# Transformer blocks with gated convolution, memory, causal and grouped attention, and feed-forward

A Trainium2 kernel in raw Bass, and a series of changes to it. Each change is traced through the code, then its result is given.

The kernel keeps the residual `x` on chip as eight tiles of 128 by 512 and streams weight units through `SLOTS = 4` slots. ACT copies each weight unit and each activation tile it multiplies to a high part, Pool and DVE subtract to get the low parts, and PE forms three products per tile into the PSUM banks `acc`. ACT and DVE drain those banks and, with PE, run the norms, the depthwise convolution and the softmax, while Pool scales the probabilities. Each engine runs its own instruction stream, and counted semaphores such as `unit_hi`, `split_lo`, `acc_free` and `at_pt` order them. DVE and ACT also keep a `Tally` each, by which they wait for their own earlier instructions.

## The inputs

The reference program's inputs, by name, type and shape:

~~~text
x: float32 [1, 512, 1024]
mem: float32 [1, 256, 1024]
g_mix: float32 [2, 1024]
w_in_a: float32 [1, 1024, 1792]
b_glu: float32 [1, 1536]
w_dw_a: float32 [1, 31, 768]
b_dw_a: float32 [1, 768]
ln_g: float32 [1, 768]
ln_b: float32 [1, 768]
g_kv: float32 [1024]
w_kvf: float32 [1024, 1548]
b_f: float32 [12]
w_in_b: float32 [1, 1024, 1024]
g_mem: float32 [1024]
w_mem_kv: float32 [2, 1024, 512]
w_out: float32 [2, 1024, 1024]
g_ffn: float32 [2, 1024]
w_up: float32 [2, 1024, 5632]
w_dw_f: float32 [2, 3, 5632]
b_dw_f: float32 [2, 5632]
w_down: float32 [2, 2816, 1024]
g_final: float32 [1024]
w_in_2: float32 [2, 1024, 2816]
w_out_2: float32 [2, 1024, 1024]
pre_g_2: float32 [2, 1024]
post_g_2: float32 [2, 1024]
ln_a_g_2: float32 [2, 512]
ln_a_b_2: float32 [2, 512]
spatial_w_2: float32 [2, 8, 128, 128]
spatial_b_2: float32 [2, 8, 128]
q_norm_g_2: float32 [2, 64]
k_norm_g_2: float32 [2, 64]
~~~

## The kernel

This version passes the check below. Parts that the changes do not touch are left out, as marked.

~~~python
from contextlib import ExitStack
import concourse.bass as bass
from concourse import mybir
P = 128
T = 512
TM = 256
D = 1024
KT = D // P
HD = 64
MIX = 768
MT = MIX // P
CW = 31
PE_TAPS = 8
DVE_TAPS = CW - PE_TAPS
ROOT_BITS = float(0x5F3759DF)
DFF = 2816
FT = DFF // P
QT = T // P
UNIT = KT * P
SLOTS = 4
AHEAD = SLOTS - 1
N_FOX = 12
N_MEM = 4
N_GQA = 8
DA = 512
AT = DA // P
RMS_EPS = 1e-6
LN_EPS = 1e-5
EPS_2 = 1e-6
NEG = -1e30
UP_UNITS = 2 * FT
DOWN_PER_TILE = 3
DOWN_UNITS = DOWN_PER_TILE * KT
U_GLU = 0
U_QM0 = U_GLU + 2 * MT
U_MEM = U_QM0 + 2
# ... lines 37 to 39 left out
U_KVF = U_DN0 + DOWN_UNITS
U_Q = U_KVF + 2 * MT + 1
# ... lines 42 to 47 left out
UNITS = U_IN2 + 2 * L2_UNITS
def accs_before(u):
    n = u
    for first in (U_DN0, U_DN1):
        inside = min(max(u - first, 0), DOWN_UNITS)
        n -= inside - inside // DOWN_PER_TILE
    return n
PARAMS = {}
# ... lines 56 to 66 left out
N_PARAMS = _place_params()
class Tally:
    def __init__(self, sem, engine):
        self.sem, self.engine, self.n, self.at = sem, engine, 0, 0
    def did(self, ins):
        self.n += 1
        ins.then_inc(self.sem, 1)
        return ins
    def wait(self):
        self.engine.wait_ge(self.sem, self.at + self.n)
    def link(self, ins):
        self.did(ins)
        self.wait()
def two_blocks(nc, wstream, xT, memT, params, consts, rope, wsT, sbT, out):
    f32, f32r, bf16 = mybir.dt.float32, mybir.dt.float32r, mybir.dt.bfloat16
    i32 = mybir.dt.int32
    ALU = mybir.AluOpType
    ACT = mybir.ActivationFunctionType
    AX = mybir.AxisListType
    MUL, ADD, SUB = ALU.mult, ALU.add, ALU.subtract
    ctx = ExitStack()
    with ctx:
# ... lines 89 to 129 left out
        def region():
            at = [h0]
            def take(name, shape, dt=f32):
                n = 4
                for m in shape[1:]:
                    n *= m
                t = put(name, shape, dt, at[0])
                at[0] += (n + 31) // 32 * 32
                assert at[0] <= h0 + 2 * FT * T * 4
                return t
            return take
# ... lines 141 to 143 left out
        headsel = cst[:, 4 * P:4 * P + 2]
        def col(name, k=0):
            return par[:, PARAMS[name] + k:PARAMS[name] + k + 1]
        take = region()
# ... lines 148 to 150 left out
        memx = take("memx", [P, KT, TM])
        mem_hi = take("mem_hi", [P, KT, TM], f32r)
        mem_lo = take("mem_lo", [P, KT, TM], f32r)
        glu = take("glu", [P, MT, T + CW - 1])
        conv = take("conv", [P, MT, T])
        qm0 = take("qm0", [P, 2, T])
        mem_kv0 = take("mem_kv0", [P, 4, TM])
        vm0 = take("vm0", [P, 2, TM])
        pt0 = [take(f"pt0_{i}", [P, 2, T]) for i in range(2)]
        sqm = [take(f"sqm{i}", [P, TM]) for i in range(2)]
        sqm_sum = take("sqm_sum", [P, TM])
        rstd_m = take("rstd_m", [P, TM])
        gate = [take(f"gate{i}", [P, T]) for i in range(2)]
        x_norm = [take(f"x_norm{i}", [P, T]) for i in range(2)]
        diag = take("diag", [P, PE_TAPS, P])
        chain = [take(f"chain{i}", [P, T]) for i in range(2)]
        take = region()
        qf = take("qf", [P, MT, T])
        kf = take("kf", [P, MT, T])
        vst = [take(f"vst{i}", [P, T]) for i in range(2)]
        vf = take("vf", [P, QT, MIX])
        qm1 = take("qm1", [P, 2, T])
        vm1 = take("vm1", [P, 2, TM])
        pt1 = [take(f"pt1_{i}", [P, QT, T]) for i in range(2)]
        fl = [take(f"fl{i}", [P, T]) for i in range(4)]
        take = region()
        qk = take("qk", [P, 5, T])
        vch = take("vch", [P, T])
        vtok = take("vtok", [P, QT, P])
        va = take("va", [P, AT, T])
        ua = take("ua", [P, AT, T])
# ... lines 182 to 190 left out
        def o_sb(m):
            return pt2[m // QT][:, m % QT, :]
        bank = [ctx.enter_context(nc.psum_tensor(f"bank{i}", [P, T], f32)) for i in range(8)]
# ... lines 194 to 199 left out
        def sem(name):
            return ctx.enter_context(nc.semaphore(name))
# ... lines 202 to 244 left out
        at_pt = sem("at_pt")
        at_o = sem("at_o")
        f_act = sem("f_act")
        f_done = sem("f_done")
        tap_mid = sem("tap_mid")
        tap0 = sem("tap0")
        taps = sem("taps")
        silu_g = sem("silu_g")
        h_mul = sem("h_mul")
        h_hi = sem("h_hi")
        h_lo = sem("h_lo")
        q_sq = sem("q_sq")
        q_gain = sem("q_gain")
        rot_up = sem("rot_up")
        rope_ok = sem("rope_ok")
        q_ok = sem("q_ok")
        ga_silu = sem("ga_silu")
        gb_silu = sem("gb_silu")
        ua_ok = sem("ua_ok")
        tok_up = sem("tok_up")
        tok_down = sem("tok_down")
        z_up = sem("z_up")
        ya_ok = sem("ya_ok")
        yb_ok = sem("yb_ok")
        out_done = sem("out_done")
        class Attention:
            pass
        attentions = []
        def attention(name, heads, causal, q_of, k_of, v_of, pt, keys, gates, tile0, read):
            a = Attention()
            a.name, a.heads, a.causal, a.pt, a.keys, a.gates, a.tile0 = name, heads, causal, pt, keys, gates, tile0
            a.q_of, a.k_of, a.v_of = q_of, k_of, v_of
            a.n = heads * QT
            a.i0 = sum(b.n for b in attentions)
            a.p0 = sum(b.heads // 2 for b in attentions)
            a.read = read
            attentions.append(a)
            return a
        def half(h):
            return slice(HD * (h % 2), HD * (h % 2) + HD)
        def mem_attention(name, qm, kv, vm, pt, read):
            return attention(
                name, N_MEM, False,
                lambda h, qt: qm[half(h), h // 2, qt * P:(qt + 1) * P],
                lambda h, nk: kv[half(h), h // 2, 0:nk],
                lambda h, kt: vm[:, kt, h * HD:(h + 1) * HD], pt, TM, None, MT, read)
        (SP_A, SP_YA, SP_F0, SP_KV, SP_Q, SP_YF, SP_F1, SP_C0, SP_YC0, SP_C1, SP_YC1) = range(11)
        att_m0 = mem_attention("m0", qm0, mem_kv0, vm0, pt0, lambda p: (split_lo, KT * SP_YA + MT + p + 1))
        att_f = attention(
            "fox", N_FOX, True,
            lambda h, qt: qf[half(h), h // 2, qt * P:(qt + 1) * P],
            lambda h, nk: kf[half(h), h // 2, 0:nk],
            lambda h, kt: vf[:, kt, h * HD:(h + 1) * HD], pt1, T, fl[3], 0,
            lambda p: (split_lo, KT * SP_YF + p + 1))
        att_m1 = mem_attention("m1", qm1, mem_kv1, vm1, pt1, lambda p: (split_lo, KT * SP_YF + MT + p + 1))
        att_g = [attention(
            f"gqa{l}", N_GQA, False,
            lambda h, qt: qk[half(h), h // 2, qt * P:(qt + 1) * P],
            lambda h, nk: qk[half(h), 4, 0:nk],
            lambda h, kt: vtok[:, kt, HD * (h % 2):HD * (h % 2) + HD], pt2, T, None, AT,
            lambda p, l=l: (yb_ok, AT * l + p + 1)) for l in range(2)]
        def keys_of(a, qt):
            return (qt + 1) * P if a.causal else a.keys
        NORMS = [("x", KT, D, RMS_EPS), ("mem", KT, D, RMS_EPS), ("ln", MT, MIX, LN_EPS), ("f0", KT, D, RMS_EPS),
# ... lines 309 to 316 left out
        STATS = ["x", "mem", "ln", "f0", "b", "f1", "fin", "pre0", "qk0", "ln0", "post0", "pre1", "qk1", "ln1", "post1"]
# ... lines 318 to 349 left out
        def _(pool):
            def low(s, u):
                pool.wait_ge(unit_hi, u + 1)
                nc.gpsimd.tensor_tensor(w_lo[s][:].rearrange("p k c -> p (k c)"), raw[s][:],
                                        w_hi[s][:].rearrange("p k c -> p (k c)").bitcast(f32),
                                        SUB).then_inc(unit_lo, 1)
            def scale_probs(a):
                for i in range(a.n):
                    nk = keys_of(a, i % QT)
                    b = a.i0 + i
                    pool.wait_ge(at_inv, b + 1)
                    nc.gpsimd.tensor_scalar(prob[b % 3][:, 0:nk], prob[b % 3][:, 0:nk], rinv[:, b % 4:b % 4 + 1],
                                            1.0, MUL, MUL).then_inc(at_p, 1)
            def lows(first, end):
                n = (end - first) // SLOTS
                if n >= 2:
# ... lines 366 to 382 left out
        def _(act):
            A = nc.scalar.activation
            own = Tally(act_did, act)
            def high(u, g=0):
                s = u % SLOTS
                if u >= SLOTS:
                    act.wait_ge(unit_used, g * SLOTS + (u - SLOTS + 1))
                act.wait_ge(unit_in[s], g * 16 + (u // SLOTS + 1) * 16)
                A(w_hi[s][:].rearrange("p k c -> p (k c)"), raw[s][:], ACT.Copy).then_inc(unit_hi, 1)
            def high_for(step):
                u = step + AHEAD
                if u < UNITS:
                    high(u)
            def split(no, gain, source, ready=None):
                for k in range(KT):
                    if ready is not None:
                        ready(k)
                    kw = {} if gain is None else {"scale": col(gain, k)}
                    A(xs_hi[:, k, :], source(k), ACT.Copy, **kw).then_inc(split_hi, 1)
            def square(name, k, source):
                base = norm_at[name][1]
                if base + k >= 2:
                    act.wait_ge(sq_added, base + k - 1)
                A(sq[(base + k) % 2][:], source, ACT.Square).then_inc(squared, 1)
            def residual(first, name):
                for m in range(KT):
                    high_for(first + m)
                    act.wait_ge(acc_free, accs_before(first + m) + 1)
                    square(name, m, x[:, m, :])
            def attend(a, hook):
                pairs = a.heads // 2
                for i in range(a.n + 6):
                    if i < a.n:
                        nk = keys_of(a, i % QT)
                        b = a.i0 + i
                        act.wait_ge(at_max, b + 1)
                        if b >= 3:
                            act.wait_ge(at_t, b - 2)
                        A(prob[b % 3][:, 0:nk], b_s[b % 4][:, 0:nk], ACT.Exp, bias=nmax[:, b % 4:b % 4 + 1],
                          accum_out=rsum[:, b % 4:b % 4 + 1]).then_inc(at_exp, 1)
                    if i >= 13 and (i - 13) % 8 == 0 and (i - 13) // 8 < pairs:
                        hook((i - 13) // 8)
            def out_high(a):
                def hook(p):
                    act.wait_ge(at_o, 2 * (a.p0 + p) + 2)
                    A(xs_hi[:, a.tile0 + p, :], b_o[(a.p0 + p) % 2][:], ACT.Copy).then_inc(split_hi, 1)
                return hook
            def values_down(no, dst, src_bank):
                act.wait_ge(vt_up, no + 1)
                A(dst, src_bank, ACT.Copy).then_inc(vt_down, 1)
            def ffn(l, up, dn, name):
                acc0 = accs_before(up)
                pairs0 = l * FT
                w0, b0 = PARAMS[f"w_dw_f{l}"], PARAMS[f"b_dw_f{l}"]
                with act.Fori(0, FT // 2) as g:
                    for j in range(2):
# ... lines 439 to 443 left out
                        for e, (src, dst) in enumerate(((u_g, t_g), (u_v, t_v))):
                            act.wait_ge(acc_free, g * 4 + (acc0 + 2 * j + e + 1))
                            if e == 0:
                                act.wait_ge(h_lo, n + (l + 1))
                            ch = pair + e * FT
                            A(dst[:], src[:, 2:T + 2], ACT.Identity, scale=par[:, bass.ds(ch * 3 + (w0 + 2), 1)],
                              bias=par[:, bass.ds(ch + b0, 1)]).then_inc(tap0, 1)
                        act.wait_ge(taps, n * 2 + 1)
                        A(t_g[:], t_g[:], ACT.Silu).then_inc(silu_g, 1)
                        act.wait_ge(h_mul, n + 1)
                        A(hid_hi[:, pair, :], t_g[:], ACT.Copy).then_inc(h_hi, 1)
                for m in range(KT):
                    for c in range(DOWN_PER_TILE):
                        high_for(dn + m * DOWN_PER_TILE + c)
                    act.wait_ge(acc_free, accs_before(dn) + m + 1)
                    square(name, m, x[:, m, :])
            act.wait_ge(params_in, 16)
            for k in range(KT):
                if k % 4 == 0:
                    act.wait_ge(x_in[k // 4], 16)
                square("x", k, x[:, k, :])
                if k in (1, 3, 5):
                    high(k // 2)
            for k in range(KT):
                act.wait_ge(x_normed, k + 1)
                A(xs_hi[:, k, :], x_norm[k % 2][:], ACT.Copy).then_inc(split_hi, 1)
            act.wait_ge(consts_in, 16)
            A(ident_b[:], ident, ACT.Copy).then_inc(consts_b, 1)
            A(mask_b[:], mask, ACT.Copy).then_inc(consts_b, 1)
            def conv_share(t):
                act.wait_ge(conv_up, t + 1)
                A(conv[:, t, :], b_s[2 + t % 2][:], ACT.Identity, bias=col("b_dw_a", t)).then_inc(conv_down, 1)
            for t in range(MT):
                high_for(2 * t)
                act.wait_ge(unit_used, 2 * t + 1)
                A(glu[:, t, CW - 1:], acc[0][:], ACT.Identity, bias=col("b_glu", t)).then_inc(acc_free, 1)
                if t:
                    conv_share(t - 1)
# ... lines 482 to 486 left out
                if t >= 2:
                    act.wait_ge(glu_ok, t - 1)
                A(gate[t % 2][:], acc[1][:], ACT.Sigmoid, bias=col("b_glu", MT + t)).then_inc(acc_free, 1)
                if t == 3:
                    act.wait_ge(mem_in, 16)
# ... lines 492 to 498 left out
            for j in range(2):
                high_for(U_QM0 + j)
                act.wait_ge(unit_used, U_QM0 + j + 1)
                A(qm0[:, j, :], acc[j % 2][:], ACT.Copy, scale=HD ** -0.5).then_inc(acc_free, 1)
                if j == 0:
                    conv_share(MT - 1)
            for j in range(8):
                high_for(U_MEM + j)
                act.wait_ge(unit_used, U_MEM + j + 1)
                dst = mem_kv0 if j < 4 else mem_kv1
                A(dst[:, j % 4, :], acc[j % 2][:, 0:TM], ACT.Copy).then_inc(acc_free, 1)
                if j == 4:
                    for t in range(MT):
                        act.wait_ge(s_cent, t + 1)
                        square("ln", t, conv[:, t, :])
            for t in range(2):
                values_down(VT_M0 + t, vm0[:, :, t * P:(t + 1) * P],
                            b_vt[t][:, 0:TM].rearrange("p (k c) -> p k c", c=P))
            for t in range(MT):
                act.wait_ge(s_norm, t + 1)
                own.link(A(conv[:, t, :], conv[:, t, :], ACT.Silu, scale=col("ln_g", t), bias=col("ln_b", t)))
                A(xs_hi[:, t, :], conv[:, t, :], ACT.Copy).then_inc(split_hi, 1)
            attend(att_m0, out_high(att_m0))
            residual(U_OUT0, "f0")
            split(SP_F0, "g_ffn0", lambda k: x[:, k, :])
            ffn(0, U_UP0, U_DN0, "b")
            split(SP_KV, "g_kv", lambda k: x[:, k, :])
            for j in range(2 * MT + 1):
                high_for(U_KVF + j)
                if MT <= j - 1 < 2 * MT:
                    t = j - 1 - MT
                    values_down(VT_F + t, vf[:, :, t * P:(t + 1) * P],
                                b_vt[t % 2][:].rearrange("p (q c) -> p q c", c=P))
            act.wait_ge(unit_used, U_Q)
            split(SP_Q, "g_mix1", lambda k: x[:, k, :])
            F = slice(0, N_FOX)
            act.wait_ge(acc_free, accs_before(U_Q))
            A(fl[1][F, :], fl[0][F, :], ACT.Abs, bias=par[F, PARAMS["b_f"]:PARAMS["b_f"] + 1]).then_inc(f_act, 1)
            act.wait_ge(f_act, 1)
# ... lines 538 to 550 left out
            for l in range(2):
                u0 = U_IN2 + l * L2_UNITS
                a0 = accs_before(u0)
                for k in range(KT):
                    act.wait_ge(x_new, KT * (X_FIN if l == 0 else X_C0) + k + 1)
                    if k == 0:
                        act.dma_start(ws_sb[:], wsT[:, l]).then_inc(l2_in, 16)
                        act.dma_start(sb_sb[:], sbT[:, l]).then_inc(l2_in, 16)
                        if l == 0:
                            act.dma_start(rope_sb[:], rope).then_inc(l2_in, 16)
                    A(xs_hi[:, k, :], x[:, k, :], ACT.Copy, scale=col(f"pre_g{l}", k)).then_inc(split_hi, 1)
                    square(f"pre{l}", k, x[:, k, :])
                for j in range(IN2_UNITS):
                    high_for(u0 + j)
                    act.wait_ge(acc_free, a0 + j + 1)
                    if j < 5:
                        A(sq_qk[:, j, :], qk[:, j, :], ACT.Square).then_inc(q_sq, 1)
                        A(qk[:, j, :], qk[:, j, :], ACT.Copy,
                          scale=col(f"qn{l}" if j < 4 else f"kn{l}")).then_inc(q_gain, 1)
                    if j == 9:
                        values_down(VT_C0 + l, vtok[:].rearrange("p q c -> p (q c)"), b_vt[0][:])
# ... lines 572 to 575 left out
                    if j == 15:
                        for t in range(AT):
                            act.wait_ge(s_norm, MT + AT * l + t + 1)
                            A(va[:, t, :], va[:, t, :], ACT.Identity, scale=col(f"lna_g{l}", t),
                              bias=col(f"lna_b{l}", t)).then_inc(s_act, 1)
                    if j in (17, 18):
                        for c in (2 * (j - 17), 2 * (j - 17) + 1):
# ... lines 583 to 588 left out
                for t in range(AT):
                    act.wait_ge(ya_ok, AT * l + t + 1)
                    if t == 0:
                        act.wait_ge(unit_used, u0 + IN2_UNITS)
                    A(xs_hi[:, t, :], ua[:, t, :], ACT.Copy).then_inc(split_hi, 1)
                def gated_high(p):
                    act.wait_ge(yb_ok, AT * l + p + 1)
                    A(xs_hi[:, AT + p, :], gb[:, p, :], ACT.Copy).then_inc(split_hi, 1)
                attend(att_g[l], gated_high)
                for m in range(KT):
                    high_for(u0 + IN2_UNITS + m)
                    act.wait_ge(acc_free, a0 + IN2_UNITS + m + 1)
                    square(f"post{l}", m, o_sb(m))
        @block.vector
        def _(dve):
            V = nc.vector
            own = Tally(dve_did, dve)
            def take_acc(u, a):
                dve.wait_ge(unit_used, u + 1)
                return acc[a % 2]
            def scaled(dst, u, width=T, by=None, factor=None):
                src = take_acc(u, accs_before(u))
                by = rstd if by is None else by
                p = dst.shape[0]
                if factor is None:
                    V.tensor_tensor(dst, src[0:p, 0:width], by[0:p, 0:width], MUL).then_inc(acc_free, 1)
                else:
                    V.scalar_tensor_tensor(out=dst, in0=src[0:p, 0:width], scalar=factor, in1=by[0:p, 0:width],
                                           op0=MUL, op1=MUL).then_inc(acc_free, 1)
            def split(no, gain, source, ready=None):
                for k in range(KT):
                    dve.wait_ge(split_hi, KT * no + k + 1)
                    kw = 1.0 if gain is None else col(gain, k)
                    V.scalar_tensor_tensor(out=xs_lo[:, k, :], in0=source(k), scalar=kw,
                                           in1=xs_hi[:, k, :].bitcast(f32), op0=MUL, op1=SUB).then_inc(split_lo, 1)
            def add_square(name, k, first_waits=True):
                base = norm_at[name][1]
                dve.wait_ge(squared, base + k + 1)
                src = sq[(base + k) % 2][:]
                if k == 0:
                    V.tensor_copy(sq_sum[:], src).then_inc(sq_added, 1)
                else:
                    dve.wait_ge(sq_added, base + k)
                    V.tensor_tensor(sq_sum[:], sq_sum[:], src, ADD).then_inc(sq_added, 1)
# ... lines 633 to 655 left out
            def spread(name, dst, width=T):
                dve.wait_ge(cast_up, cast_no[name] + 1)
                V.tensor_copy(dst[:, 0:width], b_cast[:, 0:width]).then_inc(cast_down, 1)
                dve.wait_ge(cast_down, cast_no[name] + 1)
            def residual(first, name):
                for m in range(KT):
                    u = first + m
                    src = take_acc(u, accs_before(u))
                    V.tensor_tensor(x[:, m, :], x[:, m, :], src[:], ADD).then_inc(acc_free, 1)
                    add_square(name, m)
            def attend(a, hook):
                pairs = a.heads // 2
                for i in range(a.n + 6):
                    if i < a.n:
                        nk = keys_of(a, i % QT)
                        b = a.i0 + i
                        dve.wait_ge(at_s, b + 1)
                        if b >= 4:
                            dve.wait_ge(at_exp, b - 3)
                        V.tensor_reduce(nmax[:, b % 4:b % 4 + 1], b_s[b % 4][:, 0:nk], AX.X, ALU.max,
                                        negate=True).then_inc(at_max, 1)
                    if 1 <= i <= a.n:
                        b = a.i0 + i - 1
                        dve.wait_ge(at_exp, b + 1)
                        if b >= 4:
                            dve.wait_ge(at_p, b - 3)
                        V.reciprocal(rinv[:, b % 4:b % 4 + 1], rsum[:, b % 4:b % 4 + 1]).then_inc(at_inv, 1)
                    if 2 <= i <= a.n + 1:
                        j = i - 2
                        h, qt = j // QT, j % QT
                        nt = keys_of(a, qt) // P
                        b = a.i0 + j
                        dve.wait_ge(at_t, b + 1)
                        if qt == 0 and h >= 2:
                            dve.wait_ge(at_o, 2 * a.p0 + h - 1)
                        V.tensor_copy(a.pt[h % 2][:, 0:nt, qt * P:(qt + 1) * P],
                                      b_t[b % 2][:, 0:nt * P].rearrange("p (k q) -> p k q", q=P)).then_inc(at_pt, 1)
                    if i >= 13 and (i - 13) % 8 == 0 and (i - 13) // 8 < pairs:
                        hook((i - 13) // 8)
            def out_low(a, no):
                def hook(p):
                    k = a.tile0 + p
                    dve.wait_ge(split_hi, KT * no + k + 1)
                    V.tensor_tensor(xs_lo[:, k, :], b_o[(a.p0 + p) % 2][:], xs_hi[:, k, :].bitcast(f32),
                                    SUB).then_inc(split_lo, 1)
                return hook
            def ffn(l, up, dn, name):
# ... lines 703 to 708 left out
                with dve.Fori(0, FT // 2) as g:
                    for j in range(2):
                        pair = g * 2 + j
                        n = g * 2 + (pairs0 + j)
                        for e, dst in enumerate((u_g, u_v)):
                            dve.wait_ge(unit_used, g * 4 + (up + 2 * j + e + 1))
                            V.tensor_tensor(dst[:, 2:T + 2], acc[(acc0 + e) % 2][:], rstd[:], MUL).then_inc(acc_free, 1)
                        for e, (src, dst) in enumerate(((u_g, t_g), (u_v, t_v))):
                            ch = pair + e * FT
                            dve.wait_ge(tap0, n * 2 + (e + 1))
                            V.scalar_tensor_tensor(out=dst[:], in0=src[:, 1:1 + T],
                                                   scalar=par[:, bass.ds(ch * 3 + (w0 + 1), 1)], in1=dst[:],
                                                   op0=MUL, op1=ADD).then_inc(tap_mid, 1)
                            dve.wait_ge(tap_mid, n * 2 + (e + 1))
                            V.scalar_tensor_tensor(out=dst[:], in0=src[:, 0:T],
                                                   scalar=par[:, bass.ds(ch * 3 + w0, 1)], in1=dst[:],
                                                   op0=MUL, op1=ADD).then_inc(taps, 1)
                        dve.wait_ge(taps, n * 2 + 2)
                        dve.wait_ge(silu_g, n + 1)
# ... lines 728 to 731 left out
                for m in range(KT):
                    dve.wait_ge(unit_used, dn + (m + 1) * DOWN_PER_TILE)
                    V.tensor_tensor(x[:, m, :], x[:, m, :], acc[(accs_before(dn) + m) % 2][:],
                                    ADD).then_inc(acc_free, 1)
                    add_square(name, m)
            def layer_norm(name, base, src, n):
                dve.wait_ge(sum_up, base[0] + 1)
                for t in range(n):
                    V.scalar_tensor_tensor(out=src[:, t, :], in0=b_vt[1][:], scalar=-1.0 / (n * P), in1=src[:, t, :],
                                           op0=MUL, op1=ADD).then_inc(s_cent, 1)
            def partial_sum(src, n, last):
                own.link(V.tensor_tensor(chan_sum[:], src[:, 0, :], src[:, 1, :], ADD))
                for t in range(2, n):
                    if t < n - 1:
                        own.link(V.tensor_tensor(chan_sum[:], chan_sum[:], src[:, t, :], ADD))
                    else:
                        V.tensor_tensor(chan_sum[:], chan_sum[:], src[:, t, :], ADD).then_inc(s_sum, 1)
            dve.wait_ge(params_in, 16)
            dve.wait_ge(x_in[0], 16)
            dve.wait_ge(x_in[1], 16)
            for t in range(MT):
                own.did(V.memset(glu[:, t, 0:CW - 1], 0.0))
            for k in range(KT):
                add_square("x", k)
            invert("x")
            spread("x", rstd)
            for k in range(KT + 1):
                if k < KT:
                    if k >= 2:
                        dve.wait_ge(split_lo, k - 1)
                    V.scalar_tensor_tensor(out=x_norm[k % 2][:], in0=x[:, k, :], scalar=col("g_mix0", k), in1=rstd[:],
                                           op0=MUL, op1=MUL).then_inc(x_normed, 1)
                if k:
                    dve.wait_ge(split_hi, k)
                    V.tensor_tensor(xs_lo[:, k - 1, :], x_norm[(k - 1) % 2][:], xs_hi[:, k - 1, :].bitcast(f32),
                                    SUB).then_inc(split_lo, 1)
            def conv_finish(t):
                own.wait()
                dve.wait_ge(conv_down, t + 1)
                own.link(V.tensor_tensor(conv[:, t, :], conv[:, t, :], chain[0][:], ADD))
                own.link(V.tensor_tensor(conv[:, t, :], conv[:, t, :], chain[1][:], ADD))
                if t == 0:
                    own.link(V.tensor_copy(chan_sum[:], conv[:, 0, :]))
                elif t < MT - 1:
                    own.link(V.tensor_tensor(chan_sum[:], chan_sum[:], conv[:, t, :], ADD))
                else:
                    V.tensor_tensor(chan_sum[:], chan_sum[:], conv[:, t, :], ADD).then_inc(s_sum, 1)
            def conv_tile(t):
                dve.wait_ge(acc_free, 2 * t + 2)
                V.tensor_tensor(glu[:, t, CW - 1:], glu[:, t, CW - 1:], gate[t % 2][:], MUL).then_inc(glu_ok, 1)
                if t:
                    conv_finish(t - 1)
                dve.wait_ge(glu_ok, t + 1)
                for tap in range(DVE_TAPS):
                    c = chain[tap % 2][:]
                    window, weight = glu[:, t, tap:tap + T], col("w_dw_a", t * CW + tap)
                    if tap < 2:
                        own.did(V.tensor_scalar(c, window, weight, None, MUL))
                    else:
                        dve.wait_ge(dve_did, own.n - 1)
                        own.did(V.scalar_tensor_tensor(out=c, in0=window, scalar=weight, in1=c, op0=MUL, op1=ADD))
            def mem_low(k):
                dve.wait_ge(memsplit_hi, k + 1)
                V.tensor_tensor(mem_lo[:, k, :], memx[:, k, :], mem_hi[:, k, :].bitcast(f32),
                                SUB).then_inc(memsplit_lo, 1)
            for t in range(MT):
                conv_tile(t)
                if t == 2:
                    for k in range(KT):
                        base = norm_at["mem"][1]
                        dve.wait_ge(squared, base + k + 1)
                        if k == 0:
                            V.tensor_copy(sqm_sum[:], sqm[k % 2][:]).then_inc(sq_added, 1)
                        else:
                            dve.wait_ge(sq_added, base + k)
                            V.tensor_tensor(sqm_sum[:], sqm_sum[:], sqm[k % 2][:], ADD).then_inc(sq_added, 1)
                if t == 3:
                    invert("mem")
                if t == 4:
                    spread("mem", rstd_m, TM)
                    for k in range(KT):
                        V.scalar_tensor_tensor(out=memx[:, k, :], in0=memx[:, k, :], scalar=col("g_mem", k),
                                               in1=rstd_m[:], op0=MUL, op1=MUL).then_inc(mem_normed, 1)
                    for k in range(KT):
                        mem_low(k)
            conv_finish(MT - 1)
            layer_norm("ln", (0,), conv, MT)
            for t in range(MT):
                add_square("ln", t)
            invert("ln")
            spread("ln", rstd_ln)
            for t in range(MT):
                V.tensor_tensor(conv[:, t, :], conv[:, t, :], rstd_ln[:], MUL).then_inc(s_norm, 1)
            for t in range(MT):
                dve.wait_ge(split_hi, KT * SP_YA + t + 1)
                V.tensor_tensor(xs_lo[:, t, :], conv[:, t, :], xs_hi[:, t, :].bitcast(f32), SUB).then_inc(split_lo, 1)
            attend(att_m0, out_low(att_m0, SP_YA))
            residual(U_OUT0, "f0")
            split(SP_F0, "g_ffn0", lambda k: x[:, k, :])
            invert("f0")
            spread("f0", rstd)
# ... lines 833 to 842 left out
            F = slice(0, N_FOX)
            scaled(fl[0][F, :], U_KVF + 2 * MT)
            dve.wait_ge(acc_free, accs_before(U_Q))
            own.link(V.tensor_scalar(fl[2][F, :], fl[0][F, :], par[F, PARAMS["b_f"]:PARAMS["b_f"] + 1], 0.0,
                                     ADD, ALU.min))
# ... lines 848 to 850 left out
            own.link(V.memset(fl[2][F, :], 1.0))
            V.tensor_tensor_scan(fl[3][F, :], fl[2][F, :], fl[0][F, :], 0.0, MUL, ADD).then_inc(f_done, 1)
            for t in range(MT):
                scaled(qf[:, t, :], U_Q + t, factor=HD ** -0.5)
# ... lines 855 to 865 left out
            def enter(l, update):
                for k in range(KT + 1):
                    if k < KT:
                        update(k)
                    if k > 0 and l < 2:
                        j = k - 1
                        dve.wait_ge(split_hi, KT * (SP_C0, SP_C1)[l] + j + 1)
                        V.scalar_tensor_tensor(out=xs_lo[:, j, :], in0=x[:, j, :], scalar=col(f"pre_g{l}", j),
                                               in1=xs_hi[:, j, :].bitcast(f32), op0=MUL, op1=SUB).then_inc(split_lo, 1)
                        add_square(f"pre{l}", j)
            def final_norm(k):
                V.scalar_tensor_tensor(out=x[:, k, :], in0=x[:, k, :], scalar=col("g_final", k), in1=rstd[:],
                                       op0=MUL, op1=MUL).then_inc(x_new, 1)
            enter(0, final_norm)
            for l in range(2):
# ... lines 881 to 885 left out
                for j in range(IN2_UNITS):
# ... lines 887 to 889 left out
                    if 6 <= j < 11:
# ... lines 891 to 894 left out
                        own.link(V.tensor_tensor(qk[:, t, :], qk[:, t, :], rope_sb[:, 0, :], MUL))
                        V.tensor_tensor(qk[:, t, :], qk[:, t, :], roped[:], ADD).then_inc(rope_ok, 1)
                        dve.wait_ge(rope_ok, 5 * l + t + 1)
                    if j == 7:
                        invert(f"qk{l}")
                    if j == 9:
                        dve.wait_ge(acc_free, a0 + 10)
                        partial_sum(va, AT, None)
                    if 9 <= j < 14:
# ... lines 904 to 930 left out
                for t in range(AT):
                    dve.wait_ge(split_hi, KT * no + t + 1)
                    V.tensor_tensor(xs_lo[:, t, :], ua[:, t, :], xs_hi[:, t, :].bitcast(f32), SUB).then_inc(split_lo, 1)
                def low(p):
                    dve.wait_ge(split_hi, KT * no + AT + p + 1)
                    V.tensor_tensor(xs_lo[:, AT + p, :], gb[:, p, :], xs_hi[:, AT + p, :].bitcast(f32),
                                    SUB).then_inc(split_lo, 1)
                def gated(p):
                    dve.wait_ge(at_o, 2 * (att_g[l].p0 + p) + 2)
                    dve.wait_ge(gb_silu, AT * l + p + 1)
                    V.tensor_tensor(gb[:, p, :], b_o[(att_g[l].p0 + p) % 2][:], gb[:, p, :], MUL).then_inc(yb_ok, 1)
                    if p:
                        low(p - 1)
                attend(att_g[l], gated)
                low(AT - 1)
                for m in range(KT):
                    u = u0 + IN2_UNITS + m
                    src = take_acc(u, accs_before(u))
                    V.tensor_copy(o_sb(m), src[:]).then_inc(acc_free, 1)
                    add_square(f"post{l}", m)
                invert(f"post{l}")
                spread(f"post{l}", rstd)
                def post(k):
                    own.link(V.scalar_tensor_tensor(out=o_sb(k), in0=o_sb(k), scalar=col(f"post_g{l}", k), in1=rstd[:],
                                                    op0=MUL, op1=MUL))
                    V.tensor_tensor(x[:, k, :], x[:, k, :], o_sb(k), ADD).then_inc(x_new, 1)
                enter(l + 1, post)
        @block.tensor
        def _(pe):
            MM = nc.tensor.matmul
            def products(dst, slot, k, hi, lo, start, stop):
                MM(dst, w_hi[slot][:, k, :], hi, start=start, stop=False)
                MM(dst, w_hi[slot][:, k, :], lo, start=False, stop=False)
                return MM(dst, w_lo[slot][:, k, :], hi, start=False, stop=stop)
            def unit(u, a, hi=xs_hi, lo=xs_lo, width=T, first=None, hook=None, g=0, first_sem=None):
                slot = u % SLOTS
                pe.wait_ge(unit_lo, g * SLOTS + (u + 1))
                if a >= 2:
                    pe.wait_ge(acc_free, g * SLOTS + (a - 1))
                for k in range(KT):
                    if first is not None:
                        pe.wait_ge(split_lo if first_sem is None else first_sem, first + k + 1)
                    last = products(acc[a % 2][:, 0:width], slot, k, hi[:, k, :], lo[:, k, :], k == 0, k == KT - 1)
                    if k == 3 and hook is not None:
                        hook()
                last.then_inc(unit_used, 1)
            def stat(name, src=sq_sum, tiles=QT):
                _, base = norm_at[name]
                count = NORMS[norm_at[name][0]][1]
                pe.wait_ge(sq_added, base + count)
                n = stat_no[name]
                if n:
                    pe.wait_ge(stat_inv, n)
                for q in range(tiles):
                    last = MM(b_stat[:, q:q + 1], src[:, q * P:(q + 1) * P], ones[:, 0:1], start=True, stop=True)
                last.then_inc(stat_up, 1)
            def cast(name, tiles=QT):
# ... lines 988 to 995 left out
            def values_up(no, src, parts):
# ... lines 997 to 1001 left out
                last.then_inc(vt_up, 1)
            def attend(a):
                def scores(i):
                    b = a.i0 + i
                    h, qt = i // QT, i % QT
                    nk = keys_of(a, qt)
                    if b >= 4:
                        pe.wait_ge(at_exp, b - 3)
                    dst = b_s[b % 4][:, 0:nk]
                    last = MM(dst, a.q_of(h, qt), a.k_of(h, nk), start=True, stop=not a.causal)
                    if a.causal:
                        MM(dst, ident[0:N_FOX, h:h + 1].to_broadcast([N_FOX, P]), a.gates[0:N_FOX, 0:nk],
                           start=False, stop=False)
                        last = MM(b_s[b % 4][:, nk - P:nk], ident_b[:], mask_b[:], start=False, stop=True)
                    last.then_inc(at_s, 1)
                def transposes(i):
                    b = a.i0 + i
                    pe.wait_ge(at_p, b + 1)
                    if b >= 2:
                        pe.wait_ge(at_pt, b - 1)
                    for k in range(keys_of(a, i % QT) // P):
                        last = nc.tensor.transpose(b_t[b % 2][:, k * P:(k + 1) * P],
                                                   prob[b % 3][:, k * P:(k + 1) * P], ident)
                    last.then_inc(at_t, 1)
                def output(h):
                    p = a.p0 + h // 2
                    pe.wait_ge(at_pt, a.i0 + QT * (h + 1))
                    if h % 2 == 0 and p >= 2:
                        pair = p - 2
                        b = [c for c in attentions if c.p0 <= pair][-1]
                        s, v = b.read(pair - b.p0)
                        pe.wait_ge(s, v)
                    nt = a.keys // P
                    for k in range(nt):
                        q0 = k * P if a.causal else 0
                        last = MM(b_o[p % 2][half(h), q0:T], a.v_of(h, k), a.pt[h % 2][:, k, q0:T],
                                  start=(k == 0), stop=(k == nt - 1))
                    last.then_inc(at_o, 1)
                for i in range(3):
                    scores(i)
                for i in range(a.n):
                    transposes(i)
                    if i + 3 < a.n:
                        scores(i + 3)
                    if i % QT == 1 and i > QT:
                        output(i // QT - 1)
                output(a.heads - 1)
            def ffn(l, up, dn, name, no):
# ... lines 1050 to 1062 left out
                with pe.Fori(0, 2) as g:
                    for m in range(4):
                        pe.wait_ge(acc_free, g * 4 + (a0 + m - 1))
                        for c in range(DOWN_PER_TILE):
                            u = dn + m * DOWN_PER_TILE + c
# ... lines 1068 to 1215 left out
def _tiles(w):
    import numpy as np
    rows, cols = w.shape
    pad = -rows % (KT * P)
    w = np.concatenate([w, np.zeros((pad, cols), w.dtype)]) if pad else w
    w = w.reshape(-1, KT, P, cols // P, P)
    return np.ascontiguousarray(w.transpose(3, 0, 2, 1, 4)).reshape(-1, P, UNIT)
def _pairs(w, first, second):
    import numpy as np
    a, b = _tiles(w[:, first]), _tiles(w[:, second])
    return np.stack([a, b], 1).reshape(-1, P, UNIT)
def _heads_by_pair(n_groups_first):
    return [c for t in range(4) for h in (t, t + 4) for c in range(h * HD, (h + 1) * HD)]
# ... lines 1229 to 1248 left out
def _params(a):
    import numpy as np
    cols = np.zeros((P, N_PARAMS), np.float32)
    def put(name, v):
        v = np.asarray(v)
        if v.ndim == 1:
            v = v[:, None]
        n = v.shape[0] // P
        v = v.reshape(n, P, -1).transpose(1, 0, 2).reshape(P, -1)
        cols[:, PARAMS[name]:PARAMS[name] + v.shape[1]] = v
    for l in range(2):
# ... lines 1260 to 1267 left out
        put(f"qn{l}", np.tile(a["q_norm_g_2"][l], 2))
        put(f"kn{l}", np.tile(a["k_norm_g_2"][l], 2))
# ... lines 1270 to 1294 left out
def _rope():
    import numpy as np
    inv = np.float32(10000.0) ** (-np.arange(0, 32, 2, dtype=np.float32) / np.float32(32))
    t = np.arange(T)
    pos = [(t // 64).astype(np.float32), (t % 64).astype(np.float32)]
    ang = np.stack([pos[(p % HD) // 32] * inv[p % 16] for p in range(P)])
    return np.stack([np.cos(ang), np.sin(ang)], 1).astype(np.float32)
def kernel(**inputs):
# ... lines 1303 to 1318 left out
    aps = {k: nc.dram_tensor(k, v.shape, mybir.dt.from_np(v.dtype), kind="ExternalInput").ap()
           for k, v in arrays.items()}
    out = nc.dram_tensor("out", (P, KT, T), mybir.dt.float32, kind="ExternalOutput").ap()
# ... lines 1322 to 1325 left out
~~~

## The check

Each version is built for the chip and then run in the instruction-level simulator with its race detector on. The run must end, and the outputs must be finite and agree with the reference within bounds. A version can fail by a data race (a PSUM bank conflict among them), a semaphore race, a deadlock, NaN or inf, wrong values, a read of memory that it has not written, or a refusal by the build. The simulator fills memory that was never written with NaN and refuses most reads of bytes that still belong to an earlier tile.

## Change 1, to the kernel above

This one passes the check and is taken as given; a later change starts from it.

~~~diff
--- before.py
+++ after.py
@@ -257,10 +257,8 @@
         q_gain = sem("q_gain")
         rot_up = sem("rot_up")
         rope_ok = sem("rope_ok")
-        q_ok = sem("q_ok")
         ga_silu = sem("ga_silu")
         gb_silu = sem("gb_silu")
-        ua_ok = sem("ua_ok")
         tok_up = sem("tok_up")
         tok_down = sem("tok_down")
         z_up = sem("z_up")
@@ -289,7 +287,7 @@
                 lambda h, nk: kv[half(h), h // 2, 0:nk],
                 lambda h, kt: vm[:, kt, h * HD:(h + 1) * HD], pt, TM, None, MT, read)
         (SP_A, SP_YA, SP_F0, SP_KV, SP_Q, SP_YF, SP_F1, SP_C0, SP_YC0, SP_C1, SP_YC1) = range(11)
-        att_m0 = mem_attention("m0", qm0, mem_kv0, vm0, pt0, lambda p: (split_lo, KT * SP_YA + MT + p + 1))
+        att_m0 = mem_attention("m0", qm0, mem_kv0, vm0, pt0, lambda p: (split_lo, KT * SP_YA + p + 1))
         att_f = attention(
             "fox", N_FOX, True,
             lambda h, qt: qf[half(h), h // 2, qt * P:(qt + 1) * P],
~~~

## Change 2, to the kernel above

~~~diff
--- before.py
+++ after.py
@@ -462,8 +462,8 @@
                 if k % 4 == 0:
                     act.wait_ge(x_in[k // 4], 16)
                 square("x", k, x[:, k, :])
-                if k in (1, 3, 5):
-                    high(k // 2)
+            for u in range(AHEAD):
+                high(u)
             for k in range(KT):
                 act.wait_ge(x_normed, k + 1)
                 A(xs_hi[:, k, :], x_norm[k % 2][:], ACT.Copy).then_inc(split_hi, 1)
@@ -514,6 +514,7 @@
             for t in range(2):
                 values_down(VT_M0 + t, vm0[:, :, t * P:(t + 1) * P],
                             b_vt[t][:, 0:TM].rearrange("p (k c) -> p k c", c=P))
+            attend(att_m0, out_high(att_m0))
             for t in range(MT):
                 act.wait_ge(s_norm, t + 1)
                 own.link(A(conv[:, t, :], conv[:, t, :], ACT.Silu, scale=col("ln_g", t), bias=col("ln_b", t)))
~~~

The change moves the first `AHEAD` calls of `high` behind the loop of `square("x", ...)` and adds a call of `attend(att_m0, out_high(att_m0))` ahead of the `Silu` loop. Two things are to be checked: whether each early `high(u)` precedes every wait that depends on its `unit_hi`, and whether the added call's `at_max` waits can be met without instructions queued behind it.

`high(u)` for u = 0, 1, 2 skips the `unit_used` wait because `u` is below `SLOTS`, and asks only for `unit_in[s]` at 16. Ahead of the three calls ACT waits only on `params_in`, `x_in` and `sq_added`, and DVE's `add_square` raises `sq_added` from `squared`. ACT's first wait on the chain that `unit_hi` feeds, `act.wait_ge(unit_used, 2 * t + 1)`, is queued later. This place holds.

The added `attend` opens with `act.wait_ge(at_max, b + 1)` at b = 0, so it needs `at_max` at 1. DVE's `attend(att_m0, out_low(att_m0, SP_YA))` raises it. Ahead of that call DVE meets `dve.wait_ge(split_hi, KT * SP_YA + t + 1)`, which is 9 at t = 0. ACT has raised `split_hi` eight times, once per `x_norm` tile; the ninth is the `conv` Copy in the `Silu` loop, queued behind the added call.

ACT waits for DVE's `at_max`, and DVE waits for ACT's ninth `split_hi`. The old `attend` call also remains and would repeat the m0 exponentials, but ACT parks before reaching it.

Verdict: it deadlocks.

Result: the version deadlocked.

~~~text
DeadlockException: Deadlock detected!
simulate(): machine quiescent with 51 timeline(s) still parked — deadlock:
  core 0 I-11988: parked on SemWait { wait: SyncWait { sync_type: semaphore, id: 111, ant_name: Some("unit_lo"), wait_mode: sem_ge_reg, wait_value: None, wait_reg: Some("SP_tmp_165") }, receive_overhead_ns: 0 }
  core 0 I-248: parked on SemWait { wait: SyncWait { sync_type: semaphore, id: 144, ant_name: Some("at_inv"), wait_mode: sem_ge_imm, wait_value: Some(1), wait_reg: None }, receive_overhead_ns: 35 }
  core 0 I-250: parked on DeviceAcquire { device: Engine { engine: Pool, component: WAIT_STAGE }, role: OTHER, parts: DeviceParts { mask: 65535, mode: 0 } }
  core 0 I-252: parked on DeviceAcquire { device: Engine { engine: Pool, component: WAIT_STAGE }, role: OTHER, parts: DeviceParts { mask: 65535, mode: 0 } }
[cut]
~~~

## Change 3, to the kernel above

~~~diff
--- before.py
+++ after.py
@@ -766,7 +766,7 @@
                     V.tensor_tensor(xs_lo[:, k - 1, :], x_norm[(k - 1) % 2][:], xs_hi[:, k - 1, :].bitcast(f32),
                                     SUB).then_inc(split_lo, 1)
             def conv_finish(t):
-                own.wait()
+                dve.wait_ge(dve_did, own.n - 1)
                 dve.wait_ge(conv_down, t + 1)
                 own.link(V.tensor_tensor(conv[:, t, :], conv[:, t, :], chain[0][:], ADD))
                 own.link(V.tensor_tensor(conv[:, t, :], conv[:, t, :], chain[1][:], ADD))
~~~

The change makes `conv_finish` wait for `dve_did` to reach `own.n - 1` in place of the full count that `own.wait()` asks for. Two things are to be checked: whether the last tap's write of `chain[0]` is complete before the first add reads it, and whether the last write of `chain[1]` is complete before the second add reads it.

Let N be `own.n` when tile 0's tap loop starts. The loop makes `DVE_TAPS = 23` calls of `own.did`, leaving `own.n` at N + 23. Tap 22 is even, so it writes `chain[0]` and gives increment N + 23. The new wait asks for N + 22, which taps 0 to 21 already meet. The next tile's `glu` multiply raises `glu_ok`, and `conv_down` reports ACT's copy of a `b_s` bank. DVE does not wait for that `glu_ok` ahead of the add, and `conv_down` does not report tap 22, so the add that reads `chain[0][:]` is not ordered after that write.

The Trainium skill's page on VectorE says that the DRAIN does not make a same-engine read-after-write safe. At tile 0 the `glu` multiply stands between, which that page lists as removing staleness on the chip; `conv_finish(MT - 1)` has no such instruction in front of it.

`chain[1]` is last written by tap 21, increment N + 22, inside the count. The first add also passes through `own.link`, which waits for N + 24 before the second add. That place holds, but the first add of tile 0 already races.

Verdict: it fails with a data race.

Result: the version failed with a data race.

~~~text
RaceCondition: Single-core race (core 0)
READ(chain0_107) without proper synchronization with prior op WRITE(chain0_107) which is DVE instruction #67, but this READ is only synchronized with DVE instructions through #66.
Prior Instruction I-2670 : DVE TensorScalarPtr wait:S[dve_did]>=38 out=[dt.float32@chain0_107_set:[[512, 128], [1, 512]]] in=[dt.float32@glu_91_set+22:[[3252, 128], [1, 512]], dt.float32@par_83_set+50:[[677, 128], [1, 1]], dt.float32@chain0_107_set:[[512, 128], [1, 512]]] op0=AluOpType.mult reverse0=False op1=AluOpType.add reverse1=False apply_transpose=False is_tensor_scalar_addr=False is_scalar_tensor_tensor=True is_tensor_tensor_scan=False negate_second_output=False  update:S[dve_did]++1
[cut]
~~~

## Change 4, on top of change 1

This one passes the check and is taken as given; later changes start from it.

~~~diff
--- before.py
+++ after.py
@@ -163,7 +163,7 @@
         gate = [take(f"gate{i}", [P, T]) for i in range(2)]
         x_norm = [take(f"x_norm{i}", [P, T]) for i in range(2)]
         diag = take("diag", [P, PE_TAPS, P])
-        chain = [take(f"chain{i}", [P, T]) for i in range(2)]
+        conv_b = take("conv_b", [P, T])
         take = region()
         qf = take("qf", [P, MT, T])
         kf = take("kf", [P, MT, T])
@@ -257,8 +257,10 @@
         q_gain = sem("q_gain")
         rot_up = sem("rot_up")
         rope_ok = sem("rope_ok")
+        q_ok = sem("q_ok")
         ga_silu = sem("ga_silu")
         gb_silu = sem("gb_silu")
+        ua_ok = sem("ua_ok")
         tok_up = sem("tok_up")
         tok_down = sem("tok_down")
         z_up = sem("z_up")
@@ -460,8 +462,8 @@
                 if k % 4 == 0:
                     act.wait_ge(x_in[k // 4], 16)
                 square("x", k, x[:, k, :])
-                if k in (1, 3, 5):
-                    high(k // 2)
+            for u in range(AHEAD):
+                high(u)
             for k in range(KT):
                 act.wait_ge(x_normed, k + 1)
                 A(xs_hi[:, k, :], x_norm[k % 2][:], ACT.Copy).then_inc(split_hi, 1)
@@ -763,31 +765,29 @@
                     dve.wait_ge(split_hi, k)
                     V.tensor_tensor(xs_lo[:, k - 1, :], x_norm[(k - 1) % 2][:], xs_hi[:, k - 1, :].bitcast(f32),
                                     SUB).then_inc(split_lo, 1)
-            def conv_finish(t):
+            def conv_tile(t):
+                dve.wait_ge(acc_free, 2 * t + 2)
+                V.tensor_tensor(glu[:, t, CW - 1:], glu[:, t, CW - 1:], gate[t % 2][:], MUL).then_inc(glu_ok, 1)
+                dve.wait_ge(glu_ok, t + 1)
+                own.link(V.tensor_scalar(conv_b[:], glu[:, t, 0:T], col("w_dw_a", t * CW), None, MUL))
+                for tap in range(1, DVE_TAPS):
+                    if tap == 3:
+                        dve.wait_ge(conv_down, t + 1)
+                    dst = conv[:, t, :] if tap % 2 and tap > 2 else conv_b[:]
+                    if tap > 3:
+                        dve.wait_ge(dve_did, own.n - 1)
+                    elif tap != 3:
+                        own.wait()
+                    own.did(V.scalar_tensor_tensor(out=dst, in0=glu[:, t, tap:tap + T],
+                                                   scalar=col("w_dw_a", t * CW + tap), in1=dst, op0=MUL, op1=ADD))
                 own.wait()
-                dve.wait_ge(conv_down, t + 1)
-                own.link(V.tensor_tensor(conv[:, t, :], conv[:, t, :], chain[0][:], ADD))
-                own.link(V.tensor_tensor(conv[:, t, :], conv[:, t, :], chain[1][:], ADD))
+                own.link(V.tensor_tensor(conv[:, t, :], conv[:, t, :], conv_b[:], ADD))
                 if t == 0:
                     own.link(V.tensor_copy(chan_sum[:], conv[:, 0, :]))
                 elif t < MT - 1:
                     own.link(V.tensor_tensor(chan_sum[:], chan_sum[:], conv[:, t, :], ADD))
                 else:
                     V.tensor_tensor(chan_sum[:], chan_sum[:], conv[:, t, :], ADD).then_inc(s_sum, 1)
-            def conv_tile(t):
-                dve.wait_ge(acc_free, 2 * t + 2)
-                V.tensor_tensor(glu[:, t, CW - 1:], glu[:, t, CW - 1:], gate[t % 2][:], MUL).then_inc(glu_ok, 1)
-                if t:
-                    conv_finish(t - 1)
-                dve.wait_ge(glu_ok, t + 1)
-                for tap in range(DVE_TAPS):
-                    c = chain[tap % 2][:]
-                    window, weight = glu[:, t, tap:tap + T], col("w_dw_a", t * CW + tap)
-                    if tap < 2:
-                        own.did(V.tensor_scalar(c, window, weight, None, MUL))
-                    else:
-                        dve.wait_ge(dve_did, own.n - 1)
-                        own.did(V.scalar_tensor_tensor(out=c, in0=window, scalar=weight, in1=c, op0=MUL, op1=ADD))
             def mem_low(k):
                 dve.wait_ge(memsplit_hi, k + 1)
                 V.tensor_tensor(mem_lo[:, k, :], memx[:, k, :], mem_hi[:, k, :].bitcast(f32),
@@ -812,7 +812,6 @@
                                                in1=rstd_m[:], op0=MUL, op1=MUL).then_inc(mem_normed, 1)
                     for k in range(KT):
                         mem_low(k)
-            conv_finish(MT - 1)
             layer_norm("ln", (0,), conv, MT)
             for t in range(MT):
                 add_square("ln", t)
~~~

## Change 5, on top of change 4

~~~diff
--- before.py
+++ after.py
@@ -289,7 +289,7 @@
                 lambda h, nk: kv[half(h), h // 2, 0:nk],
                 lambda h, kt: vm[:, kt, h * HD:(h + 1) * HD], pt, TM, None, MT, read)
         (SP_A, SP_YA, SP_F0, SP_KV, SP_Q, SP_YF, SP_F1, SP_C0, SP_YC0, SP_C1, SP_YC1) = range(11)
-        att_m0 = mem_attention("m0", qm0, mem_kv0, vm0, pt0, lambda p: (split_lo, KT * SP_YA + p + 1))
+        att_m0 = mem_attention("m0", qm0, mem_kv0, vm0, pt0, lambda p: (split_lo, KT * SP_YA + MT + p + 1))
         att_f = attention(
             "fox", N_FOX, True,
             lambda h, qt: qf[half(h), h // 2, qt * P:(qt + 1) * P],
@@ -462,8 +462,8 @@
                 if k % 4 == 0:
                     act.wait_ge(x_in[k // 4], 16)
                 square("x", k, x[:, k, :])
-            for u in range(AHEAD):
-                high(u)
+                if k in (1, 3, 5):
+                    high(k // 2)
             for k in range(KT):
                 act.wait_ge(x_normed, k + 1)
                 A(xs_hi[:, k, :], x_norm[k % 2][:], ACT.Copy).then_inc(split_hi, 1)
~~~

The change adds `MT` to the `split_lo` count that `att_m0`'s `read` returns and puts the first three `high` calls back among the `square("x", ...)` calls. Two things are to be checked: whether the `read` count is reached only after `out_low` has read that pair's `b_o` bank, and whether the `unit_in` waits inside `high` can be met while later squares are still queued.

`att_m0` has `N_MEM = 4` heads, hence pairs 0 and 1 in `b_o[0]` and `b_o[1]`. Pairs 2 and 3 reuse those banks, and `output` there waits for `split_lo` at 8 + 6 + p + 1, which is 15 and 16. On DVE's queue the `x_norm` loop gives increments 1 to 8, the `conv` loop 9 to 14, and `out_low` 15 and 16. The Trainium skill's PSUM page says that an increment attached to an engine instruction fires on its completion. Each of these subtractions also waited for `split_hi` at the same number, raised by `out_high`'s Copy of that bank. Both reads are over before the overwrite.

`high(0)`, `high(1)` and `high(2)` follow squares 1, 3 and 5. With `u` below `SLOTS` each skips `unit_used` and needs `unit_in[s]` at 16, one load into a slot not yet used. The readers of `raw[s]`, this `high` and Pool's `low`, both come after that load. The queued squares write `sq` and raise `squared`; they free no weight slot, and the kernel printed first passes with the three calls in these same places.

Verdict: it passes the check.

Result: the version passed the check.
